# A change to a kernel

A Trainium2 kernel in raw Bass. Each change is traced through the code before it is run; then its result is given, and at the end why.

## The inputs

From the reference program:

~~~python
D_MODEL = 2048
BATCH = 1
SEQ = 256
DEPTH = 2
N_A = DEPTH // 2
N_B = DEPTH - N_A
CHUNK = 128
D_A = D_MODEL
G_A = 16
GD_A = D_A // G_A
N_HEADS = 16
HEAD_DIM = 128
D_B = N_HEADS * HEAD_DIM
BLOCK_Q = 128
D_FF = 5632
CONV_W = 3
EPS = 1e-6
kernel_name = "yoco_gmlp_stickbreaking_hybrid"
_drawn_inputs = setup_inputs
def setup_inputs(seed: int = 0) -> dict:
    key = jax.random.key(seed)
    ks = jax.random.split(key, 24)
    f32 = jnp.float32
    def nrm(k, shape, scale):
        return jax.random.normal(k, shape, f32) * scale
    def gain(k, shape):
        return 1.0 + 0.02 * jax.random.normal(k, shape, f32)
    return {
        "x": jax.random.normal(ks[0], (BATCH, SEQ, D_MODEL), f32),
        "pre_mix_g": gain(ks[1], (DEPTH, D_MODEL)),
        "post_mix_g": gain(ks[2], (DEPTH, D_MODEL)),
        "pre_ffn_g": gain(ks[3], (DEPTH, D_MODEL)),
        "post_ffn_g": gain(ks[4], (DEPTH, D_MODEL)),
        "a_w_in": nrm(ks[5], (N_A, D_MODEL, 2 * D_A), D_MODEL ** -0.5),
        "a_v_norm_g": gain(ks[6], (N_A, D_A)),
        "a_w_spatial": nrm(ks[7], (N_A, G_A, CHUNK, CHUNK), CHUNK ** -0.5),
        "a_b_spatial": gain(ks[8], (N_A, G_A, CHUNK)),
        "a_w_out": nrm(ks[9], (N_A, D_A, D_MODEL), D_A ** -0.5),
        "kv_norm_g": gain(ks[10], (D_MODEL,)),
        "w_k": nrm(ks[11], (D_MODEL, D_B), D_MODEL ** -0.5),
        "w_v": nrm(ks[12], (D_MODEL, D_B), D_MODEL ** -0.5),
        "b_w_q": nrm(ks[13], (N_B, D_MODEL, D_B), D_MODEL ** -0.5),
        "b_w_o": nrm(ks[14], (N_B, D_B, D_MODEL), D_B ** -0.5),
        "ffn_w_up": nrm(ks[15], (DEPTH, D_MODEL, 2 * D_FF), D_MODEL ** -0.5),
        "ffn_conv_w": nrm(ks[16], (DEPTH, CONV_W, 2 * D_FF), CONV_W ** -0.5),
        "ffn_conv_b": nrm(ks[17], (DEPTH, 2 * D_FF), 0.02),
        "ffn_w_down": nrm(ks[18], (DEPTH, D_FF, D_MODEL), D_FF ** -0.5),
    }
def setup_inputs(seed=0):
    import zlib
    import numpy as np
    out = dict(_drawn_inputs(seed))
    spreads = {}
    factors = {'post_ffn_g': 3.572, 'a_v_norm_g': 16.501, 'a_b_spatial': 11.111, 'kv_norm_g': 86.701}
    for name, (base, spread) in spreads.items():
        noise = np.random.default_rng([zlib.crc32(name.encode()), seed]).standard_normal(out[name].shape)
        drawn = base * np.exp(spread * noise) if base else spread * noise
        out[name] = __import__('jax').numpy.asarray(drawn.astype(out[name].dtype))
    for name, factor in factors.items():
        out[name] = (out[name] * factor).astype(out[name].dtype)
    return out
~~~

## The kernel

This version passes the check below. Parts that the changes do not touch are left out, as marked.

~~~python
from contextlib import ExitStack
import concourse.bass as bass
from concourse import mybir
ALU = mybir.AluOpType
ACT = mybir.ActivationFunctionType
AX = mybir.AxisListType
F32 = mybir.dt.float32
F32R = mybir.dt.float32r
P = 128
BLK = 512
UK = 2
RING = 4
EPS = 1e-6
# ... lines 14 to 17 left out
        self.w, self.starts, self.step, self.pairs = w, starts, step, pairs
        self.units = w.shape[0] // (UK * P)
        self.first = before.end if before else 0
        self.block0 = before.block_end if before else 0
        self.end = self.first + 2 * pairs * self.units
        self.block_end = self.block0 + 2 * pairs
    def column(self, i, h):
        return self.starts[h] + i * self.step
    def unit(self, b):
        return self.first + b * self.units
def build_trunk(nc, x, pre_mix_g, post_mix_g, pre_ffn_g, post_ffn_g, a_w_in, a_v_norm_g, a_w_spatial,
                a_b_spatial, a_w_out, kv_norm_g, w_k, w_v, b_w_q, b_w_o, ffn_w_up, ffn_conv_w,
                ffn_conv_b, ffn_w_down, out):
    _, T, D = x.shape
    NH = T // P
    KT = D // P
    G = a_w_spatial.shape[1]
    FF = ffn_w_down.shape[1]
    FT = FF // P
    HEADS = w_k.shape[1] // P
    NB = D // BLK
    TB = BLK // P
    FP = FF // BLK
    TAPS = ffn_conv_w.shape[1]
    PAD = TAPS - 1
    ATT = T + P
    STEPS = HEADS // 2
    LAST = NB - 1
    SCALE = float(P) ** -0.5
    assert T == 2 * P and G == KT and HEADS == KT and a_w_spatial.shape[2] == P
    gate_v = Phase(None, a_w_in[0], (D, D + BLK), 2 * BLK, NB // 2)
    gate_u = Phase(gate_v, a_w_in[0], (0, BLK), 2 * BLK, NB // 2)
# ... lines 50 to 52 left out
    q_in = Phase(down0, b_w_q[0], (0, BLK), 2 * BLK, NB // 2)
    k_in = Phase(q_in, w_k, (0, BLK), 2 * BLK, NB // 2)
# ... lines 55 to 59 left out
    UP, DOWN = (up0, up1), (down0, down1)
    NORMED = (a_out, down0, b_out, down1)
    POST_GAIN = (post_mix_g[0], post_ffn_g[0], post_mix_g[1], post_ffn_g[1])
# ... lines 63 to 67 left out
    def place(name, shape, dtype, start):
        return nc.alloc_sbuf_tensor_at(name, [shape[0], *shape[1:]], dtype, offset=start)
    def sb(name, shape, dtype=F32):
        size = 4
        for n in shape[1:]:
            size *= n
        return place(name, shape, dtype, region(size))
    KB = 1024
    h = sb("h", [P, NH, D])
    raw = sb("raw", [P, RING, UK, BLK])
    w_hi = sb("w_hi", [P, RING, UK, BLK], F32R)
# ... lines 79 to 91 stand in the diff
    ws_t = place("ws_t", [P, G, P], F32, arena + 64 * KB)
    v_gain = place("v_gain", [P, D], F32, arena + 72 * KB)
    bias_row = place("bias_row", [1, G, P], F32, arena + 72 * KB)
    v_square = place("v_square", [P, G, P], F32, arena + 80 * KB)
    ws_nat = place("ws_nat", [P, G, P], F32, arena + 32 * KB)
# ... lines 97 to 99 left out
    val = place("val", [P, NH, D], F32, arena)
    q_t = place("q_t", [P, HEADS, T], F32, arena + 16 * KB)
    k_t = place("k_t", [P, HEADS, T], F32, arena + 32 * KB)
    kv_parts = place("kv_parts", [P, KT, 2, T], F32R, arena + 48 * KB)
    o_parts = place("o_parts", [P, KT, 2, T], F32R, arena + 48 * KB)
    low = sb("low", [P, TB, T])
# ... lines 106 to 119 stand in the diff
    conv_cols = sb("conv_cols", [P, 2, TAPS + 1, 2 * FT])
    half_neg = sb("half_neg", [P, KT * NH])
    block_sq = sb("block_sq", [P, NH, NB])
# ... lines 123 to 134 stand in the diff
    with ExitStack() as ctx:
        ps = ctx.enter_context(nc.psum_tensor("ps", [P, 8, BLK], F32))
        def sem(name):
            return ctx.enter_context(nc.semaphore(name))
        x_loaded = [sem(f"x_loaded{i}") for i in range(NH)]
# ... lines 140 to 143 left out
        post_gain_loaded = sem("post_gain_loaded")
# ... lines 145 to 147 left out
        spatial_turned = sem("spatial_turned")
        columns_ready = sem("columns_ready")
        ws_ready = sem("ws_ready")
# ... lines 151 to 153 left out
        unit_used = sem("unit_used")
        evacuated = sem("evacuated")
# ... lines 156 to 158 left out
        v_normed = sem("v_normed")
        group_mixed = sem("group_mixed")
# ... lines 161 to 166 stand in the diff
        h_new = sem("h_new")
# ... lines 168 to 174 stand in the diff
        conv_step = sem("conv_step")
        silu_ready = sem("silu_ready")
# ... lines 177 to 187 left out
        stored = sem("stored")
        def token_bank(h_):
            return 2 * h_
        def column_bank(h_, flip=0):
            return 4 * ((h_ + flip) % 2)
        def turned(k):
            if k < 8:
                return ps[:, k, 0:T]
            return ps[:, 4 + (k - 8) // 2, (k % 2) * T:(k % 2 + 1) * T]
        def att_slot(n):
            part = {1: "scores", 2: "softplus", 0: "weights"}.get(n % 4)
# ... lines 199 to 202 left out
        def _(sp):
            def load_pair(ph, i, fresh=False):
                for hb in range(2):
                    for u in range(ph.units):
                        k = hb * ph.units + u
                        if not (fresh and k < RING):
                            sp.wait_ge(unit_split, i * (2 * ph.units) + (ph.first + k - RING + 1))
# ... lines 210 to 212 left out
            for half in range(NH):
                sp.dma_start(h[:, half, :], x[0, half * P:(half + 1) * P, :]).then_inc(x_loaded[half], 16)
            for ph in phases:
                if ph is gate_v:
# ... lines 217 to 226 stand in the diff
            pool.memset(ident[:, :], 0.0).then_inc(constants, 1)
            pool.memset(ones[:, :], 1.0).then_inc(constants, 1)
# ... lines 229 to 232 left out
            pool.affine_select(out=later[:, :], in_=ones[:, :], compare_op=ALU.is_gt, fill=0.0,
                               base=0, pattern=[[-1, P]], channel_multiplier=1).then_inc(constants, 1)
# ... lines 235 to 255 stand in the diff
                pool.wait_ge(v_step, 7 + half)
                if half == 0:
                    pool.wait_ge(v_gain_loaded, 16)
                vh = v_nat[:, half, :, :].rearrange("p g d -> p (g d)")
                pool.tensor_tensor(vh, vh, v_gain[:, :], ALU.mult).then_inc(v_normed, 1)
            pool.wait_ge(v_normed, NH)
            pool.dma_start(bias_row[:, :, :], a_b_spatial).then_inc(bias_loaded, 16)
            for s, ph in enumerate(NORMED):
                if s == 2:
                    pool.wait_ge(weighted, STEPS)
# ... lines 266 to 272 stand in the diff
        def _(act):
            def units(base, a, b):
                for k in range(a, b):
                    slot = k % RING
                    if isinstance(base, int):
                        act.wait_ge(raw_loaded[slot], 16 * ((base + k) // RING + 1))
                    else:
                        act.wait_ge(raw_loaded[slot], base_loads[0] + 16 * (k // RING + 1))
                    if not isinstance(base, int) or base + k >= RING:
                        act.wait_ge(unit_used, base + (k - RING + 1))
                    act.copy(w_hi[:, slot, :, :], raw[:, slot, :, :]).then_inc(unit_hi, 1)
            base_loads = [None]
            def copy_low(ph, block_no, low_no, used, bank, scale=None):
                act.wait_ge(unit_used, used)
                act.wait_ge(evacuated, block_no)
                src = ps[:, bank:bank + TB, T:2 * T]
                ins = act.copy(low[:, :, :], src) if scale is None else act.mul(low[:, :, :], src, scale)
# ... lines 290 to 311 stand in the diff
                    for name in PRE_GAIN[t]:
                        to = kv_parts if name == "kv" else x_parts
                        c = GAIN_AT[name] + k
                        ins = act.activation(to[:, k, HI, :], turned(k), ACT.Copy, scale=gains[:, c:c + 1])
                    ins.then_inc(x_hi_ready, 1)
# ... lines 317 to 319 left out
            act.dma_start(gain_rows[4 * KT:5 * KT, :], kv_norm_g.rearrange("(k p) -> k p", p=P)).then_inc(rows_loaded, 16)
            act.dma_start(gain_rows[5 * KT:6 * KT, :], a_v_norm_g[0].rearrange("(k p) -> k p", p=P)
                          ).then_inc(rows_loaded, 16)
            for layer in range(2):
                r = layer * (TAPS + 1)
                act.dma_start(conv_rows[0:2 * FT, r:r + TAPS, :], ffn_conv_w[layer].rearrange("t (f p) -> f t p", p=P)
                              ).then_inc(rows_loaded, 16)
# ... lines 327 to 351 stand in the diff
                if b == 0:
                    gelu_v(LAST)
# ... lines 354 to 374 left out
            for b in range(1, NB):
                units(a_out.unit(b), 0, RING)
                square(0, b - 1)
                units(a_out.unit(b), RING, U)
# ... lines 379 to 389 stand in the diff
                    act.wait_ge(gated, j)
                act.activation(silu[:, :, :], conv[:, :, :], ACT.Silu).then_inc(silu_ready, 1)
            def ffn_high(layer, i):
                act.wait_ge(gated, i + layer * FP + 1)
                act.copy(g_parts[:, bass.ds(i * TB, TB), HI, :], conv[:, :, :]).then_inc(g_hi_ready, 1)
# ... lines 395 to 435 left out
            for ph in (q_in, k_in):
                for b in range(NB):
# ... lines 438 to 440 left out
                    done, bank = ph.block0 + b - 1, column_bank((b + 1) % 2)
                    scaled = (ph is q_in) or b == 0
                    copy_low(ph, done, None, ph.unit(b), bank, SCALE if scaled else None)
                    units(ph.unit(b), RING, U)
# ... lines 445 to 451 stand in the diff
                    act.wait_ge(att_dve, 5 * (j - 1) + 3)
                act.activation(att_log[:, :, :], ps[:, 4:6, 0:ATT], ACT.Abs).then_inc(att_act, 1)
                act.wait_ge(att_act, 4 * j + 1)
                act.activation(att_log[:, :, :], att_log[:, :, :], ACT.Exp, scale=-1.0).then_inc(att_act, 1)
# ... lines 456 to 461 left out
            for n in range(v_in.units * NB + RING):
# ... lines 463 to 468 left out
                part, j = att_slot(n)
# ... lines 470 to 493 left out
        def _(dve):
            def units(base, a, b):
                for k in range(a, b):
                    slot = k % RING
                    dve.wait_ge(unit_hi, base + (k + 1))
                    dve.tensor_tensor(w_lo[:, slot, :, :], raw[:, slot, :, :], w_hi[:, slot, :, :].bitcast(F32),
                                      ALU.subtract).then_inc(unit_split, 1)
            ordered = [0]
            def link(ins):
                ordered[0] += 1
                ins.then_inc(dve_order, 1)
                dve.wait_ge(dve_order, ordered[0])
            def add_low(to, low_no, bank, scale=None):
                dve.wait_ge(low_copied, low_no)
                src = ps[:, bank:bank + TB, 0:T]
                if scale is None:
                    dve.tensor_tensor(to, src, low[:, :, :], ALU.add).then_inc(evacuated, 1)
# ... lines 511 to 544 stand in the diff
                    for name in PRE_GAIN[t]:
                        to = kv_parts if name == "kv" else x_parts
                        c = GAIN_AT[name] + k
                        ins = dve.scalar_tensor_tensor(out=to[:, k, LO, :], in0=turned(k), scalar=gains[:, c:c + 1],
                                                       in1=to[:, k, HI, :].bitcast(F32),
                                                       op0=ALU.mult, op1=ALU.subtract)
                    ins.then_inc(x_ready, 1)
            link(dve.memset(conv_in[:, :, 0:PAD], 0.0))
            dve.wait_ge(rows_turned, 1)
# ... lines 554 to 566 stand in the diff
                    dve.wait_ge(evacuated, gate_v.block_end)
                dve.tensor_tensor(v_square[:, :, :], v_nat[:, half, :, :], v_nat[:, half, :, :], ALU.mult
                                  ).then_inc(v_step, 1)
            def sum_v(half):
                dve.wait_ge(v_step, 2 * half + 1)
                dve.tensor_reduce(v_sum[:, half, :], v_square[:, :, :], AX.X, ALU.add).then_inc(v_step, 1)
# ... lines 573 to 576 left out
            def norm_v(half):
                dve.wait_ge(v_step, 6)
                dve.tensor_tensor(v_nat[:, half, :, :], v_nat[:, half, :, :],
# ... lines 580 to 586 stand in the diff
            sum_v(0)
            units(gate_u.unit(0), RING + 1, RING + 2)
# ... lines 589 to 630 left out
            for b in range(1, NB):
                units(a_out.unit(b), 0, RING)
                gain_block(0, b - 1)
# ... lines 634 to 646 stand in the diff
                    w = conv_cols[:, layer, tap, bass.ds(tile, 1)]
                    src = conv_in[:, m, tap:tap + T]
# ... lines 649 to 651 left out
                    else:
                        ins = dve.scalar_tensor_tensor(out=conv[:, m, :], in0=src, scalar=w, in1=conv[:, m, :],
                                                       op0=ALU.mult, op1=ALU.add)
                ins.then_inc(conv_step, 1)
            def ffn_block(layer, i, part, base, a, e):
# ... lines 657 to 664 stand in the diff
                units(base, a + RING + 1, a + RING + 2)
# ... lines 666 to 670 left out
                if part:
                    dve.wait_ge(conv_step, ff * 3 + 3)
                    dve.tensor_tensor(conv[:, :, :], conv[:, :, :], silu[:, :, :], ALU.mult).then_inc(gated, 1)
                units(base, a + RING + 3, e)
                if part:
                    dve.wait_ge(g_hi_ready, i + (layer * FP + 1))
                    dve.tensor_tensor(g_parts[:, bass.ds(i * TB, TB), LO, :], conv[:, :, :],
                                      g_parts[:, bass.ds(i * TB, TB), HI, :].bitcast(F32), ALU.subtract
                                      ).then_inc(g_ready, 1)
# ... lines 680 to 686 stand in the diff
                    units(base, 0, RING)
                    ffn_block(layer, i - 1, 1, base, 0, U)
# ... lines 689 to 703 left out
            low_no = NB + 2 * FP
            for ph in (q_in, k_in):
# ... lines 706 to 716 stand in the diff
                if j:
                    dve.wait_ge(summed, j)
                dve.scalar_tensor_tensor(out=att_sp[:, :, :], in0=ps[:, 4:6, 0:ATT], scalar=0.0, in1=att_log[:, :, :],
                                         op0=ALU.max, op1=ALU.add).then_inc(att_dve, 1)
                dve.wait_ge(att_dve, 5 * j + 1)
                dve.tensor_tensor(att_sp[:, :, :], att_sp[:, :, :],
                                  mask[:, :].unsqueeze(1).to_broadcast([P, 2, ATT]), ALU.mult).then_inc(att_dve, 1)
                dve.scalar_tensor_tensor(out=log_beta[:, :, :], in0=ps[:, 4:6, 0:ATT], scalar=0.0,
                                         in1=att_log[:, :, :], op0=ALU.min, op1=ALU.subtract).then_inc(att_dve, 1)
            def att_exponent(j):
# ... lines 727 to 731 left out
                dve.tensor_tensor(att[:, 2 * j:2 * j + 2, :], att_exp[:, :, :],
                                  mask[:, :].unsqueeze(1).to_broadcast([P, 2, ATT]), ALU.mult).then_inc(att_dve, 1)
            for n in range(v_in.units * NB + RING):
# ... lines 735 to 740 stand in the diff
                elif part == "weights":
# ... lines 742 to 752 left out
            for b in range(1, NB):
                units(b_out.unit(b), 0, RING)
                gain_block(2, b - 1)
# ... lines 756 to 766 stand in the diff
                        k = hb * ph.units + u
                        slot = k % RING
                        pe.wait_ge(unit_split, i * (2 * ph.units) + (ph.first + k + 1))
# ... lines 770 to 775 stand in the diff
                                first, last = kt == 0, kt == KT - 1
                                pe.matmul(ps[:, bank + m, :], w_hi[:, slot, kk, m * P:(m + 1) * P],
                                          src[:, kt, :, :].rearrange("p a t -> p (a t)"), start=first, stop=False,
                                          skip_group_check=True)
# ... lines 780 to 785 stand in the diff
                for half in range(NH):
                    t0 = half * P
                    for kk in range(UK):
                        kt = UK * u + kk
                        first, last = kt == 0, kt == UK * ph.units - 1
                        to = ps[:, bank + half, :]
# ... lines 792 to 820 stand in the diff
                c = (r % (TAPS + 1)) * 2 * FT
# ... lines 822 to 837 stand in the diff
            pe.wait_ge(bias_loaded, 16)
            pe.wait_ge(evacuated, gate_u.block_end)
            for g2 in range(G // 2):
# ... lines 841 to 843 left out
                for j in range(4):
                    g, chunk = 2 * g2 + j // 2, j % 2
                    mm = pe.matmul(ps[:, g2, j * P:(j + 1) * P], v_nat[:, chunk, g, :], ws_t[:, g, :],
                                   start=False, stop=(j == 3), skip_group_check=True)
                mm.then_inc(group_mixed, 1)
            pe.wait_ge(group_gated, 4)
            with pe.Fori(0, a_out.pairs) as i:
# ... lines 851 to 870 stand in the diff
                        hd = 2 * j + a
                        pe.matmul(ps[:, 4 + a, 0:T], k_t[:, hd, 0:P], q_t[:, hd, :], start=True, stop=True)
                        mm = pe.matmul(ps[:, 4 + a, T:ATT], k_t[:, hd, P:T], q_t[:, hd, P:T], start=True, stop=True)
                    mm.then_inc(scored, 1)
                def sum_later(j):
                    pe.wait_ge(att_dve, 5 * j + 2)
                    if j:
                        pe.wait_ge(att_dve, 5 * (j - 1) + 4)
                    for a in range(2):
                        pe.matmul(ps[:, 6 + a, 0:ATT], later[:, :], att_sp[:, a, :], start=True, stop=False,
                                  skip_group_check=True)
                        mm = pe.matmul(ps[:, 6 + a, P:T], ones[:, :], att_sp[:, a, T:ATT], start=False, stop=True,
                                       skip_group_check=True)
                    mm.then_inc(summed, 1)
                for n in range(v_in.units * NB):
                    hb, u = n // v_in.units % 2, n % v_in.units
                    pe.wait_ge(unit_split, v_in.first + n + 1)
# ... lines 888 to 897 stand in the diff
                    for a in range(2):
# ... lines 899 to 901 left out
                        mm = pe.matmul(ps[:, j, a * T + P:(a + 1) * T], val[:, 1, hd * P:(hd + 1) * P],
                                       att[:, hd, T:ATT], start=False, stop=True, skip_group_check=True)
                    mm.then_inc(weighted, 1)
# ... lines 905 to 924 left out
~~~

## The check

Each version is built for the chip and then run in the instruction-level simulator with its race detector on. The run must end, and the outputs must be finite and agree with the reference within bounds. A version can fail by a data race, a semaphore race, a deadlock, NaN or inf, wrong values, a read of memory that it has not written, or a refusal by the build. The simulator fills memory that was never written with NaN and refuses most reads of bytes that still belong to an earlier tile.

## Change 1, to the kernel above

~~~diff
--- before.py
+++ after.py
@@ -79,13 +79,12 @@
     w_lo = sb("w_lo", [P, RING, UK, BLK], F32R)
     x_at = region(32 * KB)
     x_parts = place("x_parts", [P, KT, 2, T], F32R, x_at)
-    mixed = place("mixed", [P, NH, D], F32, x_at)
-    post_gain = place("post_gain", [P, D], F32, x_at + 16 * KB)
+    post_gain = place("post_gain", [P, D], F32, x_at)
+    mixed = place("mixed", [P, NB, NH, BLK], F32, x_at + 16 * KB)
     att = place("att", [P, HEADS, ATT], F32, x_at)
     log_beta = place("log_beta", [P, 2, ATT], F32, x_at + 24 * KB)
     att_exp = place("att_exp", [P, 2, ATT], F32, x_at + 27 * KB)
     arena = region(FT * 2 * T * 4)
-    hn = place("hn", [P, NH, D], F32, arena)
     u_t = place("u_t", [P, KT, T], F32, arena)
     v_nat = place("v_nat", [P, NH, G, P], F32, arena + 16 * KB)
     mix_parts = place("mix_parts", [P, KT, 2, T], F32R, arena + 32 * KB)
@@ -106,14 +105,19 @@
     conv_in = sb("conv_in", [P, TB, PAD + T])
     conv_at = region(TB * T * 4)
     conv = place("conv", [P, TB, T], F32, conv_at)
+    v_sum = place("v_sum", [P, NH, G], F32, conv_at + KB)
+    v_mean = place("v_mean", [P, NH, G], F32, conv_at + KB + 128)
+    v_scale = place("v_scale", [P, NH, G], F32, conv_at + KB + 256)
     att_sp = place("att_sp", [P, 2, ATT], F32, conv_at)
     silu_at = region(TB * T * 4)
     silu = place("silu", [P, TB, T], F32, silu_at)
     att_log = place("att_log", [P, 2, ATT], F32, silu_at)
+    diag = place("diag", [P, NH, P], F32, conv_at)
     junk = place("junk", [P, NH, BLK], F32, silu_at)
     ident = sb("ident", [P, P])
     later = sb("later", [P, P])
     ones = sb("ones", [P, P])
+    row_scale = sb("row_scale", [P, T])
     mask = sb("mask", [P, ATT])
     NGAIN = 6 * KT
     gains = sb("gains", [P, NGAIN])
@@ -123,12 +127,10 @@
     post_sum = sb("post_sum", [P, NH])
     post_mean = sb("post_mean", [P, NH])
     post_scale = sb("post_scale", [P, NH])
+    stream_sq = sb("stream_sq", [P, NH, NB])
     pre_sum = sb("pre_sum", [P, NH])
     pre_mean = sb("pre_mean", [P, NH])
     pre_scale = sb("pre_scale", [P, NH])
-    v_sum = sb("v_sum", [P, NH, G])
-    v_mean = sb("v_mean", [P, NH, G])
-    v_scale = sb("v_scale", [P, NH, G])
     assert at["next"] <= nc.sbuf_usable_end, at["next"] - nc.sbuf_usable_end
     GAIN_AT = {"mix0": 0, "mix1": KT, "ffn0": 2 * KT, "ffn1": 3 * KT, "kv": 4 * KT}
     PRE_GAIN = (("mix0",), ("ffn0",), ("mix1", "kv"), ("ffn1",))
@@ -161,6 +163,7 @@
         group_gated = sem("group_gated")
         group_hi = sem("group_hi")
         group_ready = sem("group_ready")
+        half_done = sem("half_done")
         squared = sem("squared")
         post_meaned = sem("post_meaned")
         post_scaled = sem("post_scaled")
@@ -168,7 +171,10 @@
         pre_squared = sem("pre_squared")
         pre_meaned = sem("pre_meaned")
         pre_scaled = sem("pre_scaled")
-        hn_ready = sem("hn_ready")
+        diag_ready = sem("diag_ready")
+        row_spread = sem("row_spread")
+        row_ready = sem("row_ready")
+        combined = sem("combined")
         x_turned = sem("x_turned")
         x_hi_ready = sem("x_hi_ready")
         x_ready = sem("x_ready")
@@ -217,10 +223,12 @@
                     load_pair(ph, 0, fresh=True)
                 with sp.Fori(1 if ph is gate_v else 0, ph.pairs) as i:
                     load_pair(ph, i)
-            for half in range(NH):
-                sp.wait_ge(h_new, NH * (len(NORMED) - 1) + half + 1)
-                sp.dma_start(out[0, half * P:(half + 1) * P, :], h[:, half, :]).then_inc(stored, 16)
-            sp.wait_ge(stored, 16 * NH)
+            for c in range(NB):
+                for half in range(NH):
+                    sp.wait_ge(h_new, NH * NB * (len(NORMED) - 1) + NH * c + half + 1)
+                    sp.dma_start(out[0, half * P:(half + 1) * P, c * BLK:(c + 1) * BLK],
+                                 h[:, half, c * BLK:(c + 1) * BLK]).then_inc(stored, 16)
+            sp.wait_ge(stored, 16 * NH * NB)
         @block.gpsimd
         def _(pool):
             pool.memset(half_neg[:, :], -0.5).then_inc(constants, 1)
@@ -235,21 +243,19 @@
             for c in (0, T):
                 pool.affine_select(out=mask[:, c:c + P], in_=mask[:, c:c + P], compare_op=ALU.is_gt, fill=0.0,
                                    base=0, pattern=[[1, P]], channel_multiplier=-1).then_inc(constants, 1)
+            def rsqrt(to, of, n, ready, done, count):
+                pool.wait_ge(ready, count)
+                pool.tensor_tensor(to, of, half_neg[:, 0:n], ALU.pow).then_inc(done, 1)
+            def pre_rsqrt(t):
+                rsqrt(pre_scale[:, :], pre_mean[:, :], NH, pre_meaned, pre_scaled, t + 1)
+            def load_post_gain(s):
+                pool.dma_start(post_gain[:, :], POST_GAIN[s].unsqueeze(0).to_broadcast([P, D])
+                               ).then_inc(post_gain_loaded, 16)
+            pre_rsqrt(0)
             pool.wait_ge(spatial_loaded, 16)
             pool.affine_select(out=ws_nat[:, :, :], in_=ws_nat[:, :, :], compare_op=ALU.is_ge, fill=0.0,
                                base=0, pattern=[[0, G], [-1, P]], channel_multiplier=1).then_inc(spatial_masked, 1)
             pool.dma_start(v_gain[:, :], a_v_norm_g[0:1, :].to_broadcast([P, D])).then_inc(v_gain_loaded, 16)
-            def rsqrt(to, of, n, ready, done, count):
-                pool.wait_ge(ready, count)
-                pool.tensor_tensor(to, of, half_neg[:, 0:n], ALU.pow).then_inc(done, 1)
-            def pre_rsqrt(t):
-                for half in range(NH):
-                    rsqrt(pre_scale[:, half:half + 1], pre_mean[:, half:half + 1], 1,
-                          pre_meaned, pre_scaled, NH * t + half + 1)
-            def load_post_gain(s):
-                pool.dma_start(post_gain[:, :], POST_GAIN[s].unsqueeze(0).to_broadcast([P, D])
-                               ).then_inc(post_gain_loaded, 16)
-            pre_rsqrt(0)
             rsqrt(v_scale[:, :, :].rearrange("p a g -> p (a g)"), v_mean[:, :, :].rearrange("p a g -> p (a g)"),
                   NH * G, v_step, v_step, 5)
             for half in range(NH):
@@ -266,7 +272,9 @@
                 else:
                     pool.wait_ge(unit_used, ph.first)
                 load_post_gain(s)
-                rsqrt(post_scale[:, :], post_mean[:, :], NH, post_meaned, post_scaled, s + 1)
+                for half in range(NH):
+                    rsqrt(post_scale[:, half:half + 1], post_mean[:, half:half + 1], 1,
+                          post_meaned, post_scaled, NH * s + half + 1)
                 if s + 1 < len(NORMED):
                     pre_rsqrt(s + 1)
         @block.scalar
@@ -290,22 +298,28 @@
                 ins.then_inc(low_copied, 1)
             def square(s, b):
                 ph = NORMED[s]
-                act.wait_ge(unit_used, ph.unit(b + 1))
-                if NB * s + b:
-                    act.wait_ge(squared, NB * s + b)
                 bank = token_bank(b % 2)
+                if s + b:
+                    act.wait_ge(squared, NH * (NB * s + b))
                 for half in range(NH):
-                    last = act.activation(junk[:, half, :], ps[:, bank + half, :], ACT.Square,
-                                          accum_out=block_sq[:, half, b:b + 1])
-                last.then_inc(squared, 1)
-            def pre_square(t):
+                    if half == 0:
+                        act.wait_ge(half_done, NB * s + b + 1)
+                    else:
+                        act.wait_ge(unit_used, ph.unit(b + 1))
+                    act.activation(junk[:, half, :], ps[:, bank + half, :], ACT.Square,
+                                   accum_out=block_sq[:, half, b:b + 1]).then_inc(squared, 1)
+            def square_stream(t, c):
+                if t:
+                    act.wait_ge(h_new, NH * (NB * (t - 1) + c + 1))
+                    act.wait_ge(squared, NH * NB * t)
+                if t + c:
+                    act.wait_ge(pre_squared, NB * t + c)
                 for half in range(NH):
                     if t == 0:
                         act.wait_ge(x_loaded[half], 16)
-                    else:
-                        act.wait_ge(h_new, NH * (t - 1) + half + 1)
-                    act.activation(hn[:, half, :], h[:, half, :], ACT.Square,
-                                   accum_out=pre_sum[:, half:half + 1]).then_inc(pre_squared, 1)
+                    last = act.activation(junk[:, half, :], h[:, half, c * BLK:(c + 1) * BLK], ACT.Square,
+                                          accum_out=stream_sq[:, half, c:c + 1])
+                last.then_inc(pre_squared, 1)
             def x_high(t, tiles):
                 for k in tiles:
                     act.wait_ge(x_turned, KT * t + (k + 1 if k < 8 else k // 2 * 2 + 2))
@@ -327,25 +341,37 @@
                 act.dma_start(conv_rows[0:2 * FT, r + TAPS, :], ffn_conv_b[layer].rearrange("(f p) -> f p", p=P)
                               ).then_inc(rows_loaded, 16)
             act.dma_start(ws_nat[:, :, :], a_w_spatial[0].rearrange("g t s -> t g s")).then_inc(spatial_loaded, 16)
-            act.wait_ge(spatial_turned, 1)
-            act.copy(ws_t[:, :, :].rearrange("p (b g) s -> p b (g s)", b=4), ps[:, 0:4, :]).then_inc(ws_ready, 1)
-            pre_square(0)
+            def turn_and_split(t, ph):
+                for c in range(NB - 1):
+                    x_high(t, range(c * TB, (c + 1) * TB))
+                    square_stream(t, c)
+                square_stream(t, NB - 1)
+                units(ph.first, RING, RING + 2)
+                x_high(t, range((NB - 1) * TB, KT))
+                units(ph.first, RING + 2, ph.units)
             units(0, 0, RING)
-            x_high(0, range(KT))
+            turn_and_split(0, gate_v)
             def gelu_v(b):
                 act.wait_ge(unit_used, gate_v.unit(b + 1))
+                act.wait_ge(pre_scaled, 1)
                 bank = token_bank(b % 2)
-                act.activation(v_nat[:, :, b * TB:(b + 1) * TB, :].rearrange("p a g d -> p a (g d)"),
-                               ps[:, bank:bank + NH, :], ACT.Gelu_apprx_tanh).then_inc(evacuated, 1)
+                for half in range(NH):
+                    last = act.activation(v_nat[:, half, b * TB:(b + 1) * TB, :].rearrange("p g d -> p (g d)"),
+                                          ps[:, bank + half, :], ACT.Gelu_apprx_tanh,
+                                          scale=pre_scale[:, half:half + 1])
+                last.then_inc(evacuated, 1)
             def gelu_u(b):
-                act.wait_ge(evacuated, gate_u.block0 + b + 1)
+                act.wait_ge(combined, b + 1)
                 tiles = u_t[:, b * TB:(b + 1) * TB, :]
                 act.activation(tiles, tiles, ACT.Gelu_apprx_tanh).then_inc(u_ready, 1)
             U = gate_v.units
-            for b in range(NB):
-                units(gate_v.unit(b), RING if b == 0 else 0, RING)
-                if b:
-                    gelu_v(b - 1)
+            for b in range(1, NB):
+                units(gate_v.unit(b), 0, RING)
+                gelu_v(b - 1)
+                if b == 2:
+                    act.wait_ge(spatial_turned, 1)
+                    act.copy(ws_t[:, :, :].rearrange("p (b g) s -> p b (g s)", b=4), ps[:, 4:8, :]
+                             ).then_inc(ws_ready, 1)
                 units(gate_v.unit(b), RING, U)
             for b in range(NB):
                 units(gate_u.unit(b), 0, RING)
@@ -379,11 +405,7 @@
             def after_normed(s, nxt):
                 units(nxt.first, 0, RING)
                 square(s, LAST)
-                pre_square(s + 1)
-                x_high(s + 1, range(0, 8))
-                for u in range(RING, nxt.units):
-                    units(nxt.first, u, u + 1)
-                    x_high(s + 1, range(2 * u, 2 * u + 2))
+                turn_and_split(s + 1, nxt)
             def ffn_gate_silu(ff_block, j):
                 act.wait_ge(conv_step, 3 * ff_block + 3)
                 if not isinstance(j, int) or j:
@@ -445,7 +467,10 @@
             def copy_value(b):
                 act.wait_ge(unit_used, v_in.unit(b + 1))
                 bank = token_bank(b % 2)
-                act.copy(val[:, :, b * BLK:(b + 1) * BLK], ps[:, bank:bank + NH, :]).then_inc(evacuated, 1)
+                for half in range(NH):
+                    last = act.activation(val[:, half, b * BLK:(b + 1) * BLK], ps[:, bank + half, :], ACT.Copy,
+                                          scale=pre_scale[:, half:half + 1])
+                last.then_inc(evacuated, 1)
             def att_softplus_1(j):
                 act.wait_ge(scored, j + 1)
                 if j:
@@ -511,34 +536,59 @@
                 else:
                     dve.scalar_tensor_tensor(out=to, in0=src, scalar=scale, in1=low[:, :, :],
                                              op0=ALU.mult, op1=ALU.add).then_inc(evacuated, 1)
+            def scale_tokens(to, block_no, low_no):
+                dve.wait_ge(evacuated, block_no + 1)
+                dve.tensor_tensor(to, to, row_scale[:, :].unsqueeze(1).to_broadcast([P, TB, T]), ALU.mult
+                                  ).then_inc(combined, 1)
             def gain_block(s, b):
-                dve.wait_ge(squared, NB * s + b + 1)
                 dve.wait_ge(post_gain_loaded, 16 * (s + 1))
                 bank = token_bank(b % 2)
                 for half in range(NH):
-                    last = dve.tensor_tensor(mixed[:, half, b * BLK:(b + 1) * BLK], ps[:, bank + half, :],
+                    dve.wait_ge(squared, NH * (NB * s + b) + half + 1)
+                    last = dve.tensor_tensor(mixed[:, b, half, :], ps[:, bank + half, :],
                                              post_gain[:, b * BLK:(b + 1) * BLK], ALU.mult)
                 last.then_inc(evacuated, 1)
             def post_norm(s):
-                link(dve.tensor_reduce(post_sum[:, :], block_sq[:, :, :], AX.X, ALU.add))
-                dve.tensor_scalar(post_mean[:, :], post_sum[:, :], 1.0 / D, EPS, ALU.mult, ALU.add
-                                  ).then_inc(post_meaned, 1)
+                for half in range(NH):
+                    dve.wait_ge(squared, NH * (NB * s + LAST) + half + 1)
+                    link(dve.tensor_reduce(post_sum[:, half:half + 1], block_sq[:, half, :], AX.X, ALU.add))
+                    dve.tensor_scalar(post_mean[:, half:half + 1], post_sum[:, half:half + 1], 1.0 / D, EPS,
+                                      ALU.mult, ALU.add).then_inc(post_meaned, 1)
                 gain_block(s, LAST)
-                dve.wait_ge(post_scaled, s + 1)
-                dve.wait_ge(evacuated, NORMED[s].block_end)
+            def update_stream(s, c):
                 for half in range(NH):
-                    dve.scalar_tensor_tensor(out=h[:, half, :], in0=mixed[:, half, :],
-                                             scalar=post_scale[:, half:half + 1], in1=h[:, half, :],
+                    if c == 0:
+                        dve.wait_ge(post_scaled, NH * s + half + 1)
+                        dve.wait_ge(evacuated, NORMED[s].block_end)
+                    hc = h[:, half, c * BLK:(c + 1) * BLK]
+                    dve.scalar_tensor_tensor(out=hc, in0=mixed[:, c, half, :],
+                                             scalar=post_scale[:, half:half + 1], in1=hc,
                                              op0=ALU.mult, op1=ALU.add).then_inc(h_new, 1)
-            def pre_norm(t):
+            def pre_means(t):
+                dve.wait_ge(pre_squared, NB * (t + 1))
+                link(dve.tensor_reduce(pre_sum[:, :], stream_sq[:, :, :], AX.X, ALU.add))
+                dve.tensor_scalar(pre_mean[:, :], pre_sum[:, :], 1.0 / D, EPS, ALU.mult, ALU.add
+                                  ).then_inc(pre_meaned, 1)
+            def pre_diagonals(t):
+                dve.wait_ge(pre_scaled, t + 1)
                 for half in range(NH):
-                    dve.wait_ge(pre_squared, NH * t + half + 1)
-                    dve.tensor_scalar(pre_mean[:, half:half + 1], pre_sum[:, half:half + 1], 1.0 / D, EPS,
-                                      ALU.mult, ALU.add).then_inc(pre_meaned, 1)
-                for half in range(NH):
-                    dve.wait_ge(pre_scaled, NH * t + half + 1)
-                    dve.tensor_scalar(hn[:, half, :], h[:, half, :], pre_scale[:, half:half + 1], None, ALU.mult
-                                      ).then_inc(hn_ready, 1)
+                    last = dve.tensor_scalar(diag[:, half, :], ident[:, :], pre_scale[:, half:half + 1], None, ALU.mult)
+                last.then_inc(diag_ready, 1)
+            def turn_and_split(t, ph):
+                for c in range(NB - 1):
+                    if t:
+                        update_stream(t - 1, c)
+                    x_low(t, range(c * TB, (c + 1) * TB))
+                if t:
+                    update_stream(t - 1, NB - 1)
+                units(ph.first, RING, RING + 2)
+                pre_means(t)
+                x_low(t, range((NB - 1) * TB, KT))
+                pre_diagonals(t)
+                units(ph.first, RING + 2, ph.units)
+            def copy_row_scale(t):
+                dve.wait_ge(row_spread, t + 1)
+                dve.tensor_copy(row_scale[:, :], ps[:, 4, 0:T]).then_inc(row_ready, 1)
             def x_low(t, tiles):
                 for k in tiles:
                     dve.wait_ge(x_hi_ready, KT * t + (k + 1 if k < 8 else k // 2 * 2 + 2))
@@ -554,13 +604,14 @@
             dve.tensor_copy(gains[:, :], ps[:, 6, 0:NGAIN]).then_inc(columns_ready, 1)
             dve.tensor_copy(conv_cols[:, :, :, :].rearrange("p l t f -> p l (t f)"),
                             ps[:, 4:6, 0:(TAPS + 1) * 2 * FT]).then_inc(columns_ready, 1)
-            pre_norm(0)
             units(0, 0, RING)
             dve.wait_ge(columns_ready, 2)
-            x_low(0, range(KT))
+            turn_and_split(0, gate_v)
             U = gate_v.units
-            units(0, RING, U)
-            for b in range(1, NB):
+            units(gate_v.unit(1), 0, 2)
+            copy_row_scale(0)
+            units(gate_v.unit(1), 2, U)
+            for b in range(2, NB):
                 units(gate_v.unit(b), 0, U)
             def square_v(half):
                 if half == 0:
@@ -580,7 +631,9 @@
                                   v_scale[:, half, :].unsqueeze(2).to_broadcast([P, G, P]), ALU.mult
                                   ).then_inc(v_step, 1)
             def add_u(b):
-                add_low(u_t[:, b * TB:(b + 1) * TB, :], b + 1, column_bank(b % 2, 1))
+                to = u_t[:, b * TB:(b + 1) * TB, :]
+                add_low(to, b + 1, column_bank(b % 2, 1))
+                scale_tokens(to, gate_u.block0 + b, b + 1)
             units(gate_u.unit(0), 0, RING)
             square_v(0)
             units(gate_u.unit(0), RING, RING + 1)
@@ -634,13 +687,8 @@
                 units(a_out.unit(b), RING, U)
             def after_normed(s, nxt):
                 units(nxt.first, 0, RING)
-                dve.wait_ge(squared, NB * (s + 1))
                 post_norm(s)
-                pre_norm(s + 1)
-                x_low(s + 1, range(0, 8))
-                for u in range(RING, nxt.units):
-                    units(nxt.first, u, u + 1)
-                    x_low(s + 1, range(2 * u, 2 * u + 2))
+                turn_and_split(s + 1, nxt)
             def ffn_taps(layer, i, part, tap, ff_block):
                 for m in range(TB):
                     tile = i * TB + (part * FT + m)
@@ -657,8 +705,9 @@
                 ff = i * 2 + (2 * FP * layer + part)
                 low_no = i * 2 + (2 * FP * layer + part + NB + 2 * NB * layer + 1)
                 add_low(conv_in[:, :, PAD:PAD + T], low_no, column_bank(part))
+                scale_tokens(conv_in[:, :, PAD:PAD + T], i * 2 + (UP[layer].block0 + part), low_no)
                 units(base, a + RING, a + RING + 1)
-                dve.wait_ge(evacuated, i * 2 + (UP[layer].block0 + part + 1))
+                dve.wait_ge(combined, low_no)
                 if part:
                     dve.wait_ge(silu_ready, i + (layer * FP + 1))
                 ffn_taps(layer, i, part, 2, ff)
@@ -680,7 +729,9 @@
             def ffn_up(layer, s):
                 ph = UP[layer]
                 after_normed(s, ph)
-                units(ph.first, U, U + RING)
+                units(ph.first, U, U + 2)
+                copy_row_scale(s + 1)
+                units(ph.first, U + 2, U + RING)
                 ffn_block(layer, 0, 0, ph.first, U, 2 * U)
                 with dve.Fori(1, ph.pairs) as i:
                     base = i * (2 * U) + ph.first
@@ -706,11 +757,15 @@
                 for b in range(NB):
                     if ph is q_in and b == 0:
                         continue
-                    units(ph.unit(b), 0, RING)
+                    units(ph.unit(b), 0, 2)
+                    if low_no == NB + 2 * FP:
+                        copy_row_scale(2)
+                    units(ph.unit(b), 2, RING)
                     low_no += 1
                     to, c = (q_t, (b - 1) % NB) if (ph is q_in or b == 0) else (k_t, b - 1)
-                    add_low(to[:, c * TB:(c + 1) * TB, :], low_no, column_bank((b + 1) % 2),
-                            SCALE if to is q_t else None)
+                    to_block = to[:, c * TB:(c + 1) * TB, :]
+                    add_low(to_block, low_no, column_bank((b + 1) % 2), SCALE if to is q_t else None)
+                    scale_tokens(to_block, ph.block0 + b - 1, low_no)
                     units(ph.unit(b), RING, U)
             def att_softplus(j):
                 dve.wait_ge(att_act, 4 * j + 3)
@@ -735,6 +790,7 @@
                 units(v_in.first, n, n + 1)
                 if n == RING - 1:
                     add_low(k_t[:, LAST * TB:(LAST + 1) * TB, :], low_no + 1, column_bank(1))
+                    scale_tokens(k_t[:, LAST * TB:(LAST + 1) * TB, :], k_in.block_end - 1, low_no + 1)
                 part, j = att_slot(n)
                 if part == "softplus":
                     att_softplus(j)
@@ -756,11 +812,12 @@
                 units(b_out.unit(b), RING, U)
             ffn_up(1, 2)
             ffn_down(1, 3)
-            dve.wait_ge(squared, NB * len(NORMED))
             post_norm(3)
+            for c in range(NB):
+                update_stream(3, c)
         @block.tensor
         def _(pe):
-            def columns_out(ph, i, src, ready, first_ready, flip=0):
+            def columns_out(ph, i, src, ready, first_ready, flip=0, t=None):
                 for hb in range(2):
                     bank = column_bank(hb, flip)
                     for u in range(ph.units):
@@ -770,6 +827,8 @@
                         pe.wait_ge(ready, first_ready + UK * u + UK)
                         if u == 0:
                             pe.wait_ge(evacuated, i * 2 + (ph.block0 + hb - 1))
+                            if t is not None and hb:
+                                pe.wait_ge(row_ready, t + 1)
                         for m in range(TB):
                             for kk in range(UK):
                                 kt = UK * u + kk
@@ -780,6 +839,8 @@
                                 mm = pe.matmul(ps[:, bank + m, 0:T], w_lo[:, slot, kk, m * P:(m + 1) * P],
                                                src[:, kt, HI, :], start=False, stop=last, skip_group_check=True)
                         mm.then_inc(unit_used, 1)
+                        if t is not None and hb == 0:
+                            turn_rest(t, u)
             def tokens_out_unit(ph, i, hb, u, src, bank):
                 k = hb * ph.units + u
                 slot = k % RING
@@ -792,29 +853,47 @@
                         pe.matmul(to, src[:, kt, HI, t0:t0 + P], w_hi[:, slot, kk, :], start=first, stop=False)
                         pe.matmul(to, src[:, kt, HI, t0:t0 + P], w_lo[:, slot, kk, :], start=False, stop=False)
                         mm = pe.matmul(to, src[:, kt, LO, t0:t0 + P], w_hi[:, slot, kk, :], start=False, stop=last)
+                    if half == 0 and last and ph in NORMED:
+                        mm.then_inc(half_done, 1)
                 mm.then_inc(unit_used, 1)
-            def tokens_out(ph, i, src, ready, count, gap=2):
+            def tokens_out(ph, i, src, ready, count, t=None):
                 for hb in range(2):
                     for u in range(ph.units):
                         pe.wait_ge(unit_split, i * (2 * ph.units) + (ph.first + hb * ph.units + u + 1))
                         pe.wait_ge(ready, count(u))
-                        if u == 0 and not (ph is gate_v and isinstance(i, int) and i == 0):
-                            pe.wait_ge(evacuated, i * 2 + (ph.block0 + hb + 1 - gap))
+                        if u == 0 and t != 0:
+                            pe.wait_ge(evacuated, i * 2 + (ph.block0 + hb - 1))
                         tokens_out_unit(ph, i, hb, u, src, token_bank(hb))
-            def turn_x(t):
-                def turn(k, half):
-                    tr = pe.transpose(turned(k)[:, half * P:(half + 1) * P], hn[:, half, k * P:(k + 1) * P], ident[:, :])
-                    return tr
-                pe.wait_ge(hn_ready, NH * t + 1)
-                for k in range(8):
-                    turn(k, 0)
-                pe.wait_ge(hn_ready, NH * t + 2)
-                for k in range(8):
-                    turn(k, 1).then_inc(x_turned, 1)
-                for k in range(8, KT):
-                    pe.wait_ge(x_ready, KT * t + 4 + (k - 8) // 2 + 1)
-                    turn(k, 0)
-                    turn(k, 1).then_inc(x_turned, 1)
+                        if t is not None and hb == 0:
+                            turn_rest(t, u)
+            def turn(t, tiles):
+                for k in tiles:
+                    if k % TB == 0:
+                        if t:
+                            pe.wait_ge(h_new, NH * (NB * (t - 1) + k // TB + 1))
+                        else:
+                            pe.wait_ge(x_loaded[0], 16)
+                            pe.wait_ge(x_loaded[1], 16)
+                    if k >= 8:
+                        pe.wait_ge(x_ready, KT * t + 4 + (k - 8) // 2 + 1)
+                    for half in range(NH):
+                        tr = pe.transpose(turned(k)[:, half * P:(half + 1) * P], h[:, half, k * P:(k + 1) * P],
+                                          ident[:, :])
+                    tr.then_inc(x_turned, 1)
+            def turn_rest(t, u):
+                if u == 1:
+                    turn(t, range(8, 12))
+                if u == 3:
+                    turn(t, range(12, KT))
+                if u == 5:
+                    pe.wait_ge(diag_ready, t + 1)
+                    for half in range(NH):
+                        mm = pe.matmul(ps[:, 4, half * P:(half + 1) * P], ones[:, :], diag[:, half, :],
+                                       start=True, stop=True)
+                    mm.then_inc(row_spread, 1)
+            def turn_first(t):
+                turn(t, range(0, 8))
+                pe.wait_ge(x_ready, KT * t + 4)
             pe.wait_ge(constants, 8)
             pe.wait_ge(rows_loaded, 16 * 8)
             for r in range(2 * (TAPS + 1)):
@@ -822,16 +901,17 @@
                 pe.transpose(ps[:, 4 + r // (TAPS + 1), c:c + 2 * FT], conv_rows[0:2 * FT, r, :],
                              ident[0:2 * FT, 0:2 * FT])
             pe.transpose(ps[:, 6, 0:NGAIN], gain_rows[0:NGAIN, :], ident[0:NGAIN, 0:NGAIN]).then_inc(rows_turned, 1)
+            pe.wait_ge(columns_ready, 2)
+            turn_first(0)
+            tokens_out(gate_v, 0, x_parts, x_ready, lambda u: UK * u + UK, t=0)
             pe.wait_ge(spatial_masked, 1)
+            pe.wait_ge(row_ready, 1)
             for g in range(G):
-                tr = pe.transpose(ps[:, g // 4, (g % 4) * P:(g % 4 + 1) * P], ws_nat[:, g, :], ident[:, :])
+                tr = pe.transpose(ps[:, 4 + g // 4, (g % 4) * P:(g % 4 + 1) * P], ws_nat[:, g, :], ident[:, :])
             tr.then_inc(spatial_turned, 1)
-            pe.wait_ge(columns_ready, 2)
-            pe.wait_ge(ws_ready, 1)
-            turn_x(0)
-            tokens_out(gate_v, 0, x_parts, x_ready, lambda u: UK * u + UK)
             with pe.Fori(1, gate_v.pairs) as i:
                 tokens_out(gate_v, i, x_parts, x_ready, lambda u: UK * u + UK)
+            pe.wait_ge(ws_ready, 1)
             with pe.Fori(0, gate_u.pairs) as i:
                 columns_out(gate_u, i, x_parts, x_ready, 0, flip=1)
             pe.wait_ge(v_normed, NH)
@@ -851,20 +931,22 @@
                 tokens_out(a_out, i, mix_parts, group_ready, lambda u: u + 1)
             for layer in range(2):
                 t = 1 + 2 * layer
-                turn_x(t)
-                with pe.Fori(0, FP) as i:
+                turn_first(t)
+                columns_out(UP[layer], 0, x_parts, x_ready, KT * t, t=t)
+                with pe.Fori(1, FP) as i:
                     columns_out(UP[layer], i, x_parts, x_ready, KT * t)
                 with pe.Fori(0, DOWN[layer].pairs) as i:
                     tokens_out(DOWN[layer], i, g_parts, g_ready, lambda u: layer * FP + (UK * u + 1) // TB + 1)
                 if layer == 1:
                     break
-                turn_x(2)
-                with pe.Fori(0, q_in.pairs) as i:
+                turn_first(2)
+                columns_out(q_in, 0, x_parts, x_ready, KT * 2, t=2)
+                with pe.Fori(1, q_in.pairs) as i:
                     columns_out(q_in, i, x_parts, x_ready, KT * 2)
                 with pe.Fori(0, k_in.pairs) as i:
                     columns_out(k_in, i, kv_parts, x_ready, KT * 2)
                 def score(j):
-                    pe.wait_ge(evacuated, k_in.block_end)
+                    pe.wait_ge(combined, NB + 2 * FP + 2 * NB)
                     if j:
                         pe.wait_ge(att_dve, 5 * (j - 1) + 3)
                     for a in range(2):
@@ -888,10 +970,11 @@
                     if u == 0:
                         pe.wait_ge(evacuated, v_in.block0 + n // v_in.units - 1)
                     tokens_out_unit(v_in, 0, hb, u, kv_parts, token_bank(hb))
-                    if n % 4 == 3:
-                        sum_later(n // 4)
+                    if n % 4 == 0 and n:
+                        sum_later(n // 4 - 1)
                     if n % 4 == 0:
                         score(n // 4)
+                sum_later(STEPS - 1)
                 pe.wait_ge(evacuated, v_in.block_end)
                 pe.wait_ge(att_dve, 5 * STEPS)
                 for j in range(STEPS):
~~~

### Trace

1. Hunks in order.
- SBUF map: `post_gain` moves to `x_at`, `mixed` becomes `[P, NB, NH, BLK]` at `x_at + 16 KB`, and `hn` goes.
- `v_sum`, `v_mean`, `v_scale` and `diag` alias `conv`. `row_scale` and `stream_sq` are new.
- New semaphores are `half_done`, `diag_ready`, `row_spread`, `row_ready` and `combined`; `hn_ready` goes.
- SP stores 8 column pieces.
- Pool runs `pre_rsqrt(0)` earlier, takes both halves at once for pre and one half at a time for post.
- ScalarE gets per-half `square`, `square_stream`, `turn_and_split`, and scaled `gelu_v` and `copy_value`; the `ws_t` copy moves to banks 4-7.
- VectorE gets `scale_tokens`, `update_stream`, `pre_means`, `pre_diagonals` and `copy_row_scale`.
- PE transposes raw `h` inside the first block, spreads the row scale into bank 4, turns the spatial weights later, and moves `sum_later`.

2. Space, in bytes. `h`, `raw`, `w_hi`, `w_lo` are 65536, `x_at` 32768, the arena 90112: 188416. `low` 4096, `conv_in` 4128, `conv` 4096, `silu` 4096 give 204832. `ident`, `later`, `ones` 1536, `row_scale` 1024, `mask` 1536, `gains` 384, `conv_cols` 2816, `half_neg` 128, `block_sq` 32 and the small ones 80 give 212368. The Trainium skill's SBUF page puts the usable part near 208 KiB, 212992 bytes. Even with each small tile rounded to 32 bytes it fits. Lines 97 to 99 and `region` are left out.

3. Does `x_high` overwrite `mixed` before it is read? A tile of `x_parts` is 2 KB, so tiles 0-3 cover `post_gain` and 8-15 cover `mixed`, 4 KB per block c. Tiles 0-3 are turned after `h_new` for c=0, and that update waits `evacuated >= NORMED[s].block_end`, past the last `post_gain` read. Tiles 8-11 lie on mixed c=0,1 and are turned after `h_new` for c=2. Tiles 12-15 lie on c=2,3 and follow c=3. Every overwritten block has been consumed.

4. `post_gain` loading at `x_at`: for s=0, 1, 3 Pool waits `unit_used >= ph.first`, after the last matmul on `x_parts`. For s=2 it waits `weighted >= 8`, after PE's last read of `att`.

5. Aliases on `conv`. `diag` is bytes 0-1023; `v_sum` starts at 1024 and each is 128 bytes, so the t=1 diagonals miss them. Conv taps come after `copy_row_scale`, which waits `row_spread`, so PE has read `diag`. `att_sp` is written after `copy_row_scale(2)`. At t=3 the attention matmuls on `att_sp` precede `b_out`, whose end precedes the diagonals.

6. `junk`: `square_stream` waits `squared >= 8*t` and `pre_squared >= 4*t+c`. `square(1, 0)` waits `squared >= 8`, and `half_done` descends from the diagonals and `pre_squared`. `square(0, 0)` has no direct wait but inherits that of `gelu_v` on `pre_scaled`, which descends from `pre_squared >= 4`.

7. PSUM banks at a turn. Tiles 0-7 take banks 0-7; tiles 8-15 share 4-7. `turn_first` waits `x_ready >= 16t+4`, freeing banks 0-3 for block 0. Tile 8 waits 16t+5 (tile 4 consumed), tile 10 waits +6, tile 12 +7, tile 14 +8. Consumers of 8 and 9 wait for both, so nobody reads bank 4 while PE writes it. The spread to bank 4 follows u=5, whose wait is `x_ready >= 16t+12`. For column phases hb=1 starts at bank 4 after `row_ready >= t+1`. For gate_v hb=1 is on banks 2-3, and the spatial transposes wait `row_ready >= 1`; u=7 had waited for all 16 tiles. Gate_u, starting on bank 4, follows `ws_ready`.

8. Could the turn deadlock? VectorE does updates and low tiles 0-7, update 2, then needs tiles 8-11, turned after u=1, which wants units 0,1 and `x_ready` 4. Then update 3, units 4,5, `pre_means`, tiles 12-15 (after u=3, needing `x_ready` 8). ScalarE reaches units 4,5 after stream squares whose `h_new` VectorE has already issued; they need u=0,1 used. `pre_diagonals` waits Pool, which follows `pre_means`. PE's wait for `diag_ready` after u=5 needs only unit 5. Units 8,9 want `unit_used` +5,+6, available, and `copy_row_scale` then wants the spread. PE's hb=1 wait is met. No cycle.

9. Is the row copy seen by the first `scale_tokens` on the same engine? For block 0 of up0 no wait descends from `row_ready`. But `scale_tokens` waits `evacuated >= block_no + 1`, raised by `add_low`, a later VectorE instruction than the copy. The skill states that VectorE is a strict FIFO and that one intervening op removes the stale read. The wait on the later op covers it.

10. `combined` counts: gate_u 4, up0 22, q and k 8, together 34, the value `score` waits for. In `ffn_block` the first `low_no` is 5 in layer 0 and 35 in layer 1. `h_new` is 8 per norm; the last store waits 24+6+1+1 = 32.

11. Per-half squares. `half_done` rises once per block, on half 0's last matmul. ScalarE reads bank+0 while PE is in bank+1. VectorE reads half 0 after `squared` 8s+2b+1, while ScalarE is on the other bank. `post_scaled` counts 2s+half+1 match Pool's loop.

12. Moved `sum_later`: at n=4 PE uses unit 4, then waits `att_dve >= 2`. Used units 0-4 let splits go to 8, enough if softplus 0 comes at n=6. `score(1)` follows `att_dve >= 3`; `sum_later(1)` at n=8 wants exponent 0, which wants only `summed` 1 from PE. `sum_later(7)` comes after the loop. The body of `att_slot`, which fixes these n, is left out.

13. Values and first reads. `ones` times the diagonal gives the scale in every row. U, conv input, Q and K are multiplied by it per token; V and gate v by `pre_scale` per partition, before the gelu. `gains` is read after `turn_first` has started, behind `columns_ready >= 2`. `copy_value` inherits Pool's write through diagonals and `unit_used`. Tile 0's `h` is behind `x_loaded`. ScalarE's [P,1] scale operands and the fp32 spread are legal.

14. Weighing: nothing printed fails. The riskiest new access is `row_scale` in the first `scale_tokens` after `copy_row_scale`, closed by `dve.wait_ge(evacuated, block_no + 1)`; next is `mixed` under `x_high`, closed by the `h_new` wait in `turn`. The remaining risk is the hidden attention slots and the thin space margin. The forecast is a pass.

Verdict before the run: it passes the check (chance of passing: 80 in 100).

### Result

The version passed the check.

## Why change 1 passed

A near version failed with a data race:

~~~text
RaceCondition: Single-core race (core 0)
READ(mixed_54) without proper synchronization with prior op WRITE(x_parts_53) which is DVE instruction #171, but this READ is only synchronized with DVE instructions through #169.
[cut]
~~~

From that version to this one:

~~~diff
--- before.py
+++ after.py
@@ -80,6 +80,6 @@
     x_at = region(32 * KB)
     x_parts = place("x_parts", [P, KT, 2, T], F32R, x_at)
-    mixed = place("mixed", [P, NH, D], F32, x_at)
-    post_gain = place("post_gain", [P, D], F32, x_at + 16 * KB)
+    post_gain = place("post_gain", [P, D], F32, x_at)
+    mixed = place("mixed", [P, NB, NH, BLK], F32, x_at + 16 * KB)
     att = place("att", [P, HEADS, ATT], F32, x_at)
     log_beta = place("log_beta", [P, 2, ATT], F32, x_at + 24 * KB)
@@ -546,5 +546,5 @@
                 for half in range(NH):
                     dve.wait_ge(squared, NH * (NB * s + b) + half + 1)
-                    last = dve.tensor_tensor(mixed[:, half, b * BLK:(b + 1) * BLK], ps[:, bank + half, :],
+                    last = dve.tensor_tensor(mixed[:, b, half, :], ps[:, bank + half, :],
                                              post_gain[:, b * BLK:(b + 1) * BLK], ALU.mult)
                 last.then_inc(evacuated, 1)
@@ -562,5 +562,5 @@
                         dve.wait_ge(evacuated, NORMED[s].block_end)
                     hc = h[:, half, c * BLK:(c + 1) * BLK]
-                    dve.scalar_tensor_tensor(out=hc, in0=mixed[:, half, c * BLK:(c + 1) * BLK],
+                    dve.scalar_tensor_tensor(out=hc, in0=mixed[:, c, half, :],
                                              scalar=post_scale[:, half:half + 1], in1=hc,
                                              op0=ALU.mult, op1=ALU.add).then_inc(h_new, 1)
~~~

The easiest place to break is inside `turn_and_split`, where updates of `h` from `mixed` alternate with writes of `x_parts` over the same 32 KB. A tile of `x_parts` is 2 KB. Here `mixed` starts at `x_at + 16 * KB` with 4 KB per column block, so tiles 0-3 lie on `post_gain`, 4-7 on neither, 8-11 on blocks 0 and 1, and 12-15 on blocks 2 and 3. PE turns tiles 8-11 after `h_new` for block 2 and 12-15 after block 3 (`pe.wait_ge(h_new, NH * (NB * (t - 1) + k // TB + 1))`), so every block is consumed before it is overwritten.

The near version put `mixed` at `x_at` as `[P, NH, D]`: half 0 filled bytes 0-8191, exactly tiles 0-3. Those are written after update 0, and update 1 then reads half 0, block 1, which is tile 1's bytes. The message names that kind of pair, a read of `mixed` after a VectorE write of `x_parts`; that it is tile 1 and update 1 is likely. More ordering would not have helped, because the data is already replaced. That follows from the code; the resulting values were not run. The deciding rule, that aliased bytes must be consumed before the new owner writes, comes from the code.

On a chip. No chip run of this version is shown, and a pass in the simulator leaves that open.

The trace in hindsight. The forecast was right. Step 3 decided it: it laid the 2 KB tiles over the 4 KB blocks and found each block consumed first, which is what the near version lacked. Step 14 ranked `row_scale` above this place, though the near failure lies in `mixed`. The space sum of 212368, the bank waits, the `combined` total of 34 and the last store's 32 all recount. Step 12 rests on left-out lines: the slots of `att_slot`, and "which wants only `summed` 1", since the start of `att_exponent` is not printed. Step 2 rests on the unprinted `region`. The pass settles, for the simulator, the space fit, the slot order and step 9's wait.

To carry over. When a change interleaves the consumption of one buffer with writes to another that aliases it, lay both out in bytes and check for each piece that its last read precedes the overwrite; a layout ordered by half can fail where one ordered by column block holds.
